# A change to a kernel

A Trainium2 kernel in raw Bass. Each change is traced through the code before it is run; then its result is given, and at the end why.

## The inputs

From the reference program:

~~~python
D_MODEL = 1024
BATCH = 1
SEQ = 256
DEPTH = 1
CHUNK = 64
SG_BLOCK = 128
A_WIDTH = 1024
A_GROUPS = 8
A_GROUP_DIM = A_WIDTH // A_GROUPS
B_WIDTH = 1024
B_GROUPS = 8
CONV_WIDTH = 3
D_FF = 4 * D_MODEL
N_BRANCHES = 2
EPS = 1e-6
IN_COLS = 2 * A_WIDTH + 3 * B_WIDTH + N_BRANCHES * D_MODEL
D_MIX = D_MODEL
D_MLSTM = D_MIX // 2
D_MOBA = D_MIX - D_MLSTM
MLSTM_HEADS = 4
MLSTM_HEAD_DIM = D_MLSTM // MLSTM_HEADS
MLSTM_CHUNK = 64
CONV_WIDTH_2 = 4
MOBA_HEADS = 8
MOBA_HEAD_DIM = D_MOBA // MOBA_HEADS
MOBA_BLOCK = 256
MOBA_TOPK = 3
MOBA_Q_CHUNK = 32
N_GROUPS = 4
EXPERTS_PER_GROUP = 8
N_EXPERTS = N_GROUPS * EXPERTS_PER_GROUP
EXPERT_TOPK = 2
D_EXPERT = 512
MOE_ROW_BLOCK = 256
IN_COLS_2 = 4 * D_MLSTM + 2 * MLSTM_HEADS + 3 * D_MOBA
_drawn_inputs = setup_inputs
def setup_inputs(seed=0):
    out = dict(first_inputs(seed))
    for name, value in second_inputs(seed + 1).items():
        if name != "x":
            out[name + "_2"] = value
    return out
def setup_inputs(seed=0):
    import zlib
    import numpy as np
    out = dict(_drawn_inputs(seed))
    spreads = {}
    factors = {'b_gate': 8.0,
     'b_ada_2': 2.906,
     'g_norm1_2': 8.0,
     'b_conv_2': 8.0,
     'g_mlstm_head_2': 8.0,
     'g_norm2_2': 5.031,
     'b_router_group_2': 8.0,
     'b_router_expert_2': 8.0,
     'g_final_2': 2.86}
    for name, (base, spread) in spreads.items():
        noise = np.random.default_rng([zlib.crc32(name.encode()), seed]).standard_normal(out[name].shape)
        drawn = base * np.exp(spread * noise) if base else spread * noise
        out[name] = __import__('jax').numpy.asarray(drawn.astype(out[name].dtype))
    for name, factor in factors.items():
        out[name] = (out[name] * factor).astype(out[name].dtype)
    return out
~~~

## The kernel

This version passes the check below. Parts that the changes do not touch are left out, as marked.

~~~python
import numpy as np
import concourse.bass as bass
from concourse import mybir
DT = mybir.dt
# ... lines 5 to 10 stand in the diff
EPS = 1e-6
D = 1024
BIG = 1.0e30
FAR = 4096.0
NE = 32
SLOTS = 64
NOV = 8
RAW = 6
RING = 3
# ... lines 20 to 41 left out
TURNED = {"x": 0, "a": 4, "z": 8, "b": 12, "m": 16, "f": 20, "x2": 24, "mix": 28, "x3": 30}
SPLIT = {"h": 0, "a": 8, "c": 12, "m": 16, "f": 20, "n": 28, "mx": 36}
X_AT = {"1": 0, "2": 4, "3": 8, "4": 12}
ST_AT = {"1": 0, "2": 2}
# ... lines 46 to 52 stand in the diff
OUT = {"ml0": 1, "av0": 2, "av1": 3, "ml1": 4}
ROWS = {4: 1, 5: 2}
class Half:
    def __init__(self, i, kind, src, chunks, info, nth, raw, before):
        self.i, self.kind, self.src, self.chunks, self.info = i, kind, src, chunks, info
        self.nth = nth
        self.raw, self.before = raw, before
# ... lines 60 to 66 left out
class Kit:
    def __init__(self, nc, A, out):
        self.A, self.out, self.nc = A, out, nc
        self.S = Sems(nc)
        self.bank = [nc.alloc_psum_tensor(f"bank{i}", [128, 512], F32) for i in range(8)]
# ... lines 72 to 74 left out
        def slot(name, k, shape, dt=F32, off=0):
            n = int(np.prod(shape[1:])) * 4
            assert off + n <= 8192, name
            return nc.alloc_sbuf_tensor_at(name, shape, dt, offset=slots + 8192 * k + off)
        def small(name, shape, dt=F32):
            n = (int(np.prod(shape[1:])) * 4 + 31) // 32 * 32
            t = nc.alloc_sbuf_tensor_at(name, shape, dt, offset=rest[0])
            rest[0] += n
            assert rest[0] <= 229360, name
            return t
        self.raw = [nc.alloc_sbuf_tensor_at(f"raw{i}", [128, 2048], F32, offset=base + 8192 * i) for i in range(RAW)]
        self.whi = [nc.alloc_sbuf_tensor_at(f"whi{i}", [128, 2048], F32R, offset=base + 8192 * (RAW + i))
                    for i in range(RING)]
        self.wlo = [nc.alloc_sbuf_tensor_at(f"wlo{i}", [128, 2048], F32R, offset=base + 8192 * (RAW + RING + i))
                    for i in range(RING)]
        self.cst = small("cst", [128, NCST])
        self.vec = small("vec", [128, NVEC])
        self.st = small("st", [128, 128])
        self.tab = small("tab", [128, 6, 2, 32])
        self.ovf = small("ovf", [128, 32], I32)
        self.sc = small("silu_c", [128, 8])
        self.ada_cols = small("ada_cols", [128, 32])
        self.a1 = small("a1", [128, 8])
        self.a2c = small("a2c", [128, 8])
        self.acol = small("acol", [128, 2, 4])
# ... lines 100 to 105 stand in the diff
        self.ow = small("ow", [128, 2, NOV])
        self.x = slot("x", 0, [128, 2, 1024])
        self.hh = slot("hh", 1, [128, 8, 256], F32R)
# ... lines 109 to 121 left out
        self.gate1b = slot("gate1b", 11, [128, 1024])
# ... lines 123 to 164 left out
        self.mix = slot("mix", 10, [128, 2, 1024])
        self.junk1 = slot("junk1", 1, [128, 128], F32, 4096)
        self.ghb = slot("ghb", 1, [128, 512], F32, 4608)
# ... lines 168 to 177 stand in the diff
        self.th = nc.alloc_sbuf_tensor_at("th", [128, 2, 1024], F32R, offset=base + 8192 * RAW)
        self.tl = nc.alloc_sbuf_tensor_at("tl", [128, 2, 1024], F32R, offset=base + 8192 * (RAW + RING))
        self.XT = nc.alloc_sbuf_tensor_at("XT", [128, 5, 8, SLOTS], F32, offset=slots)
# ... lines 181 to 195 left out
    def C(self, n, lo=0, hi=None, rows=slice(0, 128)):
        return self.cst[rows, CST[n] + lo:CST[n] + (CW[n] if hi is None else hi)]
    def V(self, n, k, rows=slice(0, 128)):
        return self.vec[rows, VEC[n] + k:VEC[n] + k + 1]
    def stat(self, k, n=1):
        return self.st[:, k:k + n]
    def order_weights(self):
        A, self.halves, self.of, n_ada = self.A, [], {"mm": [], "ada": []}, [0]
        self.piece_of, self.in_raw = {}, {}
        def add(kind, src, chunks, info=None):
# ... lines 206 to 253 left out
        part = {"gu": A["w_expert_gate_up_2"], "d": A["w_expert_down_2"]}
# ... lines 255 to 267 left out
    def expert_buffers(self, slot, base):
        S, n_mm = self.S, len(self.mm)
        self.ebuf = []
        def buffer(tensor, sem, before, *freed):
            self.ebuf.append((tensor, S[sem], before, freed))
# ... lines 273 to 278 stand in the diff
                    buffer(slot(f"es{k}", k, [128, 2048]), f"es{k}", 0, ("out_mm", OUT["ml1"]))
            else:
                h = self.in_raw[r]
                buffer(self.raw[r], f"raw{r}", h.loaded, ("lo", h.nth + 1))
        buffer(slot("es10", 10, [128, 2048]), "es10", 0, ("turned", TURNED["mix"] + 2))
        assert (n_mm - RING) % RING == 0
        for n in range(n_mm - RING + 1, n_mm):
            for k, side in enumerate(("whi", "wlo")):
                w = (n % RING) + RING * k
                t = self.nc.alloc_sbuf_tensor_at(f"e_{side}{n % RING}", [128, 2048], F32, offset=base + 8192 * (RAW + w))
# ... lines 289 to 295 stand in the diff
    def landed(self, h, c):
        return (self.S[f"first{c // 2}"], 16) if h.i == 0 else (self.S[f"raw{h.raw}"], h.loaded)
    def hidden(self, j):
# ... lines 299 to 305 left out
    def weights(self, i):
        return self.ebuf[i % len(self.ebuf)][0]
    def loaded(self, i):
        _, sem, before, _ = self.ebuf[i % len(self.ebuf)]
        return sem, before + 16 * (i // len(self.ebuf) + 1)
    def place_psum(self):
        S, self.at, self.before = self.S, {}, {}
        freed = [None] * 8
        def use(name, *places):
            self.at[name] = [self.bank[b] for b, _, _ in places]
            self.before[name] = [freed[b] for b, _, _ in places if freed[b] is not None]
            for b, sem, value in places:
                freed[b] = (S[sem], value)
# ... lines 319 to 401 left out
        use("av0", (2, "x_lo", SPLIT["mx"] + 1))
        use("av1", (3, "x_lo", SPLIT["mx"] + 2))
        use("ml1", (5, "mnum", 3), (4, "mnum", 4))
        use("shift", (0, "router", ROUTER["br"]))
# ... lines 406 to 418 stand in the diff
        def block_uses(base, n):
            p0 = base // 4
            for q in range(4):
                use(f"gat{p0}_{q}", ((2, 3, 1, 2)[q], f"xt{q % 2}", 4 * p0 + q // 2 * 2 + 2))
# ... lines 423 to 439 left out
def pe_program(e, K):
    S, raw, whi, wlo, bank, C = K.S, K.raw, K.whi, K.wlo, K.bank, K.C
    def free(use):
        for sem, value in K.before[use]:
            e.wait_ge(sem, value)
    def turn(use, src, k):
# ... lines 446 to 451 left out
        m.then_inc(S["turned"], 1)
# ... lines 453 to 464 left out
    def part(side, n, c):
        if n in PIECED and c < 3:
            e.wait_ge(S[f"{side}_p"], 3 * PIECED.index(n) + c + 1)
        elif n in PIECED or c == 0:
            e.wait_ge(S[side], n + 1)
    def dense_half(n, xh, xl, hf, banks, start, stop, ready=None, each=None):
        s = n % RING
        for c in range(4):
            k = 4 * hf + c
            part("hi", n, c)
            if ready:
                e.wait_ge(S["x_hi"], ready(k))
            for t in range(2):
                o = banks[t][:, :]
                a_h, a_l = xh[:, k, 128 * t:128 * t + 128], xl[:, k, 128 * t:128 * t + 128]
                r_h, r_l = whi[s][:, 512 * c:512 * c + 512], wlo[s][:, 512 * c:512 * c + 512]
                e.matmul(o, a_h, r_h, start=start and c == 0, stop=False)
                if t == 0:
                    part("lo", n, c)
                e.matmul(o, a_h, r_l, start=False, stop=False)
                if ready and t == 0:
                    e.wait_ge(S["x_lo"], ready(k))
                m = e.matmul(o, a_l, r_h, start=False, stop=stop and c == 3)
            if each and c < 2:
                each(c)
        m.then_inc(S["used"], 1)
    def dense(use, n, xh, xl, ready=None, mid=None):
# ... lines 492 to 496 left out
    def dense_turned(use, n, xh, xl, ready=None, mid=None, each=None):
# ... lines 498 to 523 left out
    for _ in range(4):
# ... lines 525 to 615 left out
    for g in range(1, 8):
# ... lines 617 to 620 left out
        ff2_half(g - 1, 0, 40 + 4 * g, (0, 1)).then_inc(S["used"], 1)
        ff2_half(g - 1, 1, 41 + 4 * g, (0, 1)).then_inc(S["used"], 1)
    e.wait_ge(S["zl"], 16)
    def turn_x2(t, ks):
        for k in ks:
# ... lines 626 to 628 left out
            if t:
                m.then_inc(S["turned"], 1)
    for t in range(2):
        for q in range(2):
            if t and q:
                for k in range(4):
                    free(f"x2T{k}")
                e.wait_ge(S["x"], X_AT["2"] + 2)
# ... lines 637 to 639 left out
            if t and q:
                m0.then_inc(S["used"], 1)
                m1.then_inc(S["used"], 1)
# ... lines 643 to 651 left out
    def last_rows():
        free("adar10")
        e.wait_ge(S["ada_st"], 8 * 11 + 8)
        for k in range(2):
# ... lines 656 to 665 stand in the diff
    e.wait_ge(S["x"], X_AT["2"] + 4)
    turn_x2(1, (2, 3))
    free("adac6")
    e.wait_ge(S["ada_st"], 8 * 9 + 8)
    last_cols((6, 7))
    free("Rb")
# ... lines 672 to 722 left out
    def att_turn(half):
        e.wait_ge(S["att"], 2 * half + 2)
        free(f"pt{half}")
        for i in range(12):
# ... lines 727 to 729 left out
            if i % 4 == 3:
                m.then_inc(S["pt_mm"], 1)
# ... lines 732 to 764 left out
    free("shift")
    e.wait_ge(S["router"], ROUTER["sum"])
    e.matmul(K.at["shift"][0][:, 0:36], C("ones"), K.wrq[:, :], start=True, stop=True).then_inc(S["shift_mm"], 1)
    def turn_h(t):
        free(f"mxT{t}")
        e.wait_ge(S["hm"], 4 * t + 4)
# ... lines 771 to 810 stand in the diff
            m.then_inc(S["route_mm"], 1)
    def keep_x(t, q):
        free(f"moe{2 * t + q}")
        return e.matmul(K.at[f"moe{2 * t + q}"][0][:, :], C("ident"), K.x[:, t, 512 * q:512 * q + 512], start=True,
                        stop=False, skip_group_check=True)
    last(0, 0)
    last(0, 1)
# ... lines 818 to 845 stand in the diff
            if p == 0 and q == 2:
                e.wait_ge(S["tl"], 3)
            b = K.at[f"gat{p}_{q}"][0]
            for c in range(2):
                o = 128 * (2 * q + c)
                for i, (src, t) in enumerate(((K.th, 0), (K.tl, 0), (K.th, 1), (K.tl, 1))):
# ... lines 852 to 856 left out
        def turn_p(p):
            free(f"turn{p}")
            e.wait_ge(S["PP"], 2 * (p // 2) + 2)
            if p == 0:
                e.wait_ge(S["rt"], RT["weights"])
# ... lines 862 to 893 left out
        def down(j, halves=(0, 1)):
# ... lines 895 to 970 left out
def act_program(e, K):
    S, raw, whi, bank, V, stat = K.S, K.raw, K.whi, K.bank, K.V, K.stat
# ... lines 973 to 987 left out
        e.activation(junk, src, ACT.Square, accum_out=stat(k)).then_inc(S["sq"], 1)
    def root(nth, k, w=2):
        e.wait_ge(S["ms"], nth)
        e.activation(stat(k, w), stat(k, w), ACT.Sqrt).then_inc(S["sd"], 1)
# ... lines 992 to 1007 left out
    for q in range(8):
# ... lines 1009 to 1011 left out
        e.activation(K.hh[:, q, :], K.at[f"xT{q % 4}"][0][:, 256 * (q // 4):256 * (q // 4) + 256], ACT.Copy,
                     scale=V("g_mix", q)).then_inc(S["x_hi"], 1)
# ... lines 1014 to 1023 left out
    def leave(use, p, dst, o, fn, done, scaled=True):
# ... lines 1025 to 1128 left out
    def f_hi(q):
        e.wait_ge(S["used"], 36)
        for k in (2 * q, 2 * q + 1):
            e.wait_ge(S["turned"], TURNED["f"] + k + 1)
            for c in range(2):
                e.activation(K.fh[:, 2 * k + c, :], K.at[f"fT{k}"][0][:, 256 * c:256 * c + 256], ACT.Copy,
                             scale=V("g_ff", 2 * k + c)).then_inc(S["x_hi"], 1)
# ... lines 1136 to 1207 left out
    def conv2(c0):
        e.wait_ge(S["gw_s"], 4)
        e.wait_ge(S["qT"], 2 if c0 == 0 else 4)
        for c in range(c0, c0 + 4):
            e.activation(K.qc[:, c, :], K.qT[:, c, :], ACT.Identity, scale=V("conv2", 24 + c),
                         bias=V("bconv2", c)).then_inc(S["conv0"], 1)
# ... lines 1214 to 1218 left out
    for s_ in range(2):
        e.wait_ge(S["pen"], 2)
        d = K.ET[:, :, s_, 128 * s_:256]
        e.activation(d, d, ACT.Exp, scale=-1.0).then_inc(S["et_e"], 1)
# ... lines 1223 to 1227 left out
    e.wait_ge(S["used"], 82)
# ... lines 1229 to 1235 left out
    for half in range(2):
        Sx = K.SX[half]
        e.wait_ge(S["mix_mm"], MIX["s"] + half + 1)
# ... lines 1239 to 1242 left out
    for half in range(2):
        Sx, k = K.SX[half], 72 + 28 * half
        e.wait_ge(S["mx"], 3 * half + 3)
        for hq in range(4):
            for t, o in ((0, slice(0, 128)), (1, slice(128, 384))):
                e.activation(Sx[:, hq, o], Sx[:, hq, o], ACT.Exp, bias=stat(k + 4 * t + hq), scale=ASC,
                             accum_out=stat(k + 8 + 4 * t + hq)).then_inc(S["exp"], 1)
    e.wait_ge(S["used"], 84)
    for t in range(2):
        e.activation(K.vmt[:, t, :, 0:128], K.at["VM"][t][:, :].rearrange("p (h d) -> p h d", h=4),
                     ACT.Copy).then_inc(S["vmt"], 1)
    hi(85)
# ... lines 1255 to 1261 stand in the diff
            i = 4 * t + h
            e.wait_ge(S["mnum"], 2 * t + h // 2 + 1)
            if i:
                e.wait_ge(S["sq"], 16 + i)
# ... lines 1266 to 1272 stand in the diff
    leave("OM", 42, K.omt, 0, ACT.Sigmoid, "omt", False)
    def mix_hi(k, n):
        e.wait_ge(S["out_mm"], OUT[f"av{k - 2}"])
        e.activation(K.mxh[:, 2 * k:2 * k + 2, :], two(K.at[f"av{k - 2}"][0]), ACT.Copy).then_inc(S["x_hi"], 1)
    def head_hi(t):
        e.wait_ge(S["turned"], TURNED["mix"] + 1 + t)
# ... lines 1279 to 1283 left out
    head_squares(1)
    root(6, 44, 4)
    root(7, 60, 4)
# ... lines 1287 to 1298 stand in the diff
                     K.at[f"x3T{t}{g}"][0][:, :].rearrange("p (c s) -> p c s", c=4), ACT.Copy).then_inc(S["h2T_a"], 1)
    def normed(t):
        e.wait_ge(S["rs"], 8 + t)
        e.wait_ge(S["used"], len(K.mm) - RING + 1)
        e.activation(K.th[:, t, :], K.x[:, t, :], ACT.Copy, scale=stat(4 * t)).then_inc(S["th"], 1)
    x3_squares(0, 0)
    x3_squares(0, 1)
    root(8, 0, 1)
    turned_x(0, 0)
    turned_x(0, 1)
# ... lines 1309 to 1322 stand in the diff
        e.wait_ge(S["rt"], RT["gap"])
        e.activation(rs[:, :, 8:9], rs[:, :, 8:9], ACT.Exp).then_inc(S["rx"], 1)
    def blocks(base, n):
# ... lines 1326 to 1353 left out
        def gathered(p, q):
# ... lines 1355 to 1357 left out
            for c in range(2):
                k = 2 * q + c
                for o, i, n in K.ring_of(p):
                    b = K.at[f"gat{p}_{q}"][0][:, 256 * c + SLOTS * i:256 * c + SLOTS * (i + n)]
                    m = e.activation(K.XT[:, o:o + n, k, :], b.rearrange("p (x s) -> p x s", x=n), ACT.Identity,
                                     scale=K.a2c[:, k:k + 1], bias=K.ada_cols[:, 16 + k:17 + k])
# ... lines 1364 to 1398 left out
    for t in range(2):
        e.wait_ge(S["comb" if t else "comb_t0"], NE)
        for n in range(2):
            if n:
                e.wait_ge(S["fin"], 2 * t + 1)
            e.activation(K.sqx[:, t, 512 * n:512 * n + 512], K.at[f"moe{2 * t + n}"][0][:, :], ACT.Square,
                         scale=1.0 / 32, accum_out=stat(8 * t + n)).then_inc(S["sq"], 1)
# ... lines 1406 to 1411 left out
def dve_program(e, K):
    S, raw, whi, wlo, bank, C, V, stat = K.S, K.raw, K.whi, K.wlo, K.bank, K.C, K.V, K.stat
# ... lines 1414 to 1448 left out
        e.tensor_scalar(stat(k, w), stat(k, w), 1.0 / n, EPS, ALU.mult, ALU.add).then_inc(S["ms"], 1)
# ... lines 1450 to 1541 left out
        e.tensor_tensor(K.cl[:, o, :], K.y[:, o, :], K.ch[:, o, :].bitcast(F32), ALU.subtract).then_inc(S["x_lo"], 1)
# ... lines 1543 to 1667 left out
    e.tensor_scalar(stat(28, 2), stat(28, 2), 1.0 / D, EPS * EPS, ALU.mult, ALU.add).then_inc(S["ms"], 1)
# ... lines 1669 to 1672 left out
        e.tensor_scalar(K.diag[:, t, :], C("ident"), stat(28 + t), None, ALU.mult).then_inc(S["diag"], 1)
    e.tensor_scalar(stat(24, 2), stat(24, 2), 1.0 / D, EPS, ALU.mult, ALU.add).then_inc(S["ms"], 1)
# ... lines 1675 to 1749 left out
    for s_ in range(2):
        d = K.ET[:, :, s_, 128 * s_:128 * s_ + 128]
        e.tensor_tensor(d, d, C("pen_st").unsqueeze(1).broadcast_to([128, 4, 128]), ALU.add).then_inc(S["pen"], 1)
# ... lines 1753 to 1759 left out
    for half in range(2):
        Sx, k = K.SX[half], 72 + 28 * half
        b = K.at[f"att{half}"]
        e.wait_ge(S["mix_mm"], MIX["s"] + half + 1)
        e.tensor_tensor(Sx[:, :, 0:128], b[0][:, :].rearrange("p (h s) -> p h s", h=4),
                        pen.broadcast_to([128, 4, 128]), ALU.add).then_inc(S["S_d"], 1)
        for q in range(2):
            e.wait_ge(S["S_a"], 2 * half + q + 1)
            e.tensor_tensor(Sx[:, 2 * q:2 * q + 2, 256:384],
                            b[1 + q][:, :].rearrange("p (h s) -> p h s", h=2)[:, :, 128:256],
                            pen.broadcast_to([128, 2, 128]), ALU.add).then_inc(S["S_d"], 1)
        e.wait_ge(S["S_d"], 3 * half + 3)
        e.tensor_reduce(stat(k, 4), Sx[:, :, 0:128], AX, ALU.max, negate=False).then_inc(S["mx"], 1)
        e.tensor_reduce(stat(k + 4, 4), Sx[:, :, 128:384], AX, ALU.max, negate=False).then_inc(S["mx"], 1)
        e.wait_ge(S["mx"], 3 * half + 2)
        e.tensor_scalar(stat(k, 8), stat(k, 8), -ASC, None, ALU.mult).then_inc(S["mx"], 1)
    e.wait_ge(S["et_e"], 2)
    for h in range(4):
        e.wait_ge(S["mix_mm"], MIX["m"] + h + 1)
# ... lines 1779 to 1782 left out
    for half in range(2):
# ... lines 1784 to 1787 left out
        for t, o in ((0, slice(0, 128)), (1, slice(128, 384))):
            e.tensor_tensor(Sx[:, :, o], Sx[:, :, o],
                            stat(k + 16 + 4 * t, 4).unsqueeze(2).broadcast_to([128, 4, o.stop - o.start]),
                            ALU.mult).then_inc(S["att"], 1)
# ... lines 1792 to 1801 stand in the diff
        e.wait_ge(S["out_mm"], OUT[f"ml{t}"])
        for n in range(2):
            if n:
                e.wait_ge(S["mden"], 4 * t + 2)
            for i in range(2):
                d, s_ = b[i][:, 0:258].rearrange("p (h d) -> p h d", h=2)[:, :, 128], stat(k + 2 * i, 2)
                if n:
                    ins = e.scalar_tensor_tensor(out=s_, in0=d, scalar=-1.0, in1=s_, op0=ALU.mult, op1=ALU.max)
                else:
                    ins = e.tensor_tensor(s_, d, K.ecol[:, t, 2 * i:2 * i + 2], ALU.max)
                ins.then_inc(S["mden"], 1)
# ... lines 1813 to 1815 left out
        for i in range(2):
            e.tensor_tensor(K.mix[:, t, 256 * i:256 * i + 256].rearrange("p (h d) -> p h d", h=2),
                            b[i][:, 0:258].rearrange("p (h d) -> p h d", h=2)[:, :, 0:128],
                            stat(k + 2 * i, 2).unsqueeze(2).broadcast_to([128, 2, 128]), ALU.mult).then_inc(S["mnum"], 1)
# ... lines 1820 to 1825 left out
    e.tensor_tensor(K.wrp[:, :, :], K.wr[:, :, :], K.ada_cols[:, 16:24].unsqueeze(2).broadcast_to([128, 8, 36]),
                    ALU.mult).then_inc(S["router"], 1)
    e.wait_ge(S["router"], ROUTER["sum"] - 1)
    e.tensor_reduce(K.wrq[:, :], K.wrp[:, :, :].rearrange("p c n -> p n c"), AX, ALU.add).then_inc(S["router"], 1)
    lo(87)
    e.scalar_tensor_tensor(out=K.a2c[:, :], in0=K.ada_cols[:, 24:32], scalar=1.0, in1=K.vec[:, VEC["g2"]:VEC["g2"] + 8],
                           op0=ALU.add, op1=ALU.mult).then_inc(S["router"], 1)
    e.wait_ge(S["router"], ROUTER["a2c"])
    def mix_lo(k, n):
        e.wait_ge(S["x_hi"], SPLIT["mx"] + n)
        e.tensor_tensor(K.mxl[:, 2 * k:2 * k + 2, :], two(K.at[f"av{k - 2}"][0]),
                        K.mxh[:, 2 * k:2 * k + 2, :].bitcast(F32), ALU.subtract).then_inc(S["x_lo"], 1)
# ... lines 1838 to 1841 left out
    for t in range(2):
        e.tensor_tensor(K.omt[:, t, :], K.omt[:, t, :], K.ghb[:, :], ALU.mult).then_inc(S["og"], 1)
        k = 44 + 16 * t
        e.wait_ge(S["sq"], 20 + 4 * t)
        e.tensor_scalar(stat(k, 4), stat(k, 4), 1.0 / 128, EPS, ALU.mult, ALU.add).then_inc(S["ms"], 1)
    e.tensor_tensor(K.wrs[:, :, :], K.wr[:, :, :], K.a2c[:, :].unsqueeze(2).broadcast_to([128, 8, 36]),
                    ALU.mult).then_inc(S["router"], 1)
    e.wait_ge(S["shift_mm"], 1)
    e.tensor_tensor(K.brb[:, :], K.brb[:, :], K.at["shift"][0][:, 0:36], ALU.add).then_inc(S["router"], 1)
    for t in range(2):
        k = 44 + 16 * t
        e.wait_ge(S["sd"], 6 + t)
        e.reciprocal(stat(k, 4), stat(k, 4)).then_inc(S["rs"], 1)
        e.wait_ge(S["rs"], 6 + t)
# ... lines 1856 to 1860 left out
    def head_lo(t):
        e.wait_ge(S["x_hi"], SPLIT["mx"] + 3 + t)
        e.tensor_tensor(K.mxl[:, 0:4, 128 * t:128 * t + 128],
                        K.at[f"mxT{t}"][0][:, :].rearrange("p (c s) -> p c s", c=4),
                        K.mxh[:, 0:4, 128 * t:128 * t + 128].bitcast(F32), ALU.subtract).then_inc(S["x_lo"], 1)
    lo(88)
# ... lines 1867 to 1887 stand in the diff
        e.wait_ge(S["rs"], 8 + t)
# ... lines 1889 to 1904 stand in the diff
    e.wait_ge(S["router"], ROUTER["br"])
    e.wait_ge(S["rs"], 9)
    for t in range(2):
        e.scalar_tensor_tensor(out=lg[:, t, :], in0=K.at["route"][0][:, 36 * t:36 * t + 36], scalar=stat(4 * t),
                               in1=K.brb[:, :], op0=ALU.mult, op1=ALU.add).then_inc(S["lg"], 1)
    e.wait_ge(S["lg"], 2)
    n_rt = [0]
    def step(ins):
        n_rt[0] += 1
        ins.then_inc(S["rt"], 1)
# ... lines 1915 to 1939 stand in the diff
    e.wait_ge(S["route_mm"], ROUTE["rank"] + 1)
    ranked = K.at["rank"][0][:, 0:64].rearrange("p (t n) -> p t n", t=2)
    def weigh(part):
        if part == 0:
# ... lines 1944 to 1950 stand in the diff
            step(e.reciprocal(rs[:, :, 9:10], rs[:, :, 9:10]))
            step(e.tensor_tensor(rs[:, :, 9:10], rs[:, :, 9:10], rs[:, :, 1:2], ALU.mult))
            step(e.tensor_tensor(rs[:, :, 8:9], rs[:, :, 8:9], rs[:, :, 9:10], ALU.mult))
            step(e.tensor_tensor(WT, WT, wide(rs[:, :, 9:10], 32), ALU.mult))
            step(e.tensor_tensor(T2, T2, wide(rs[:, :, 8:9], 32), ALU.mult))
            step(e.tensor_tensor(WT, WT, T2, ALU.add))
    e.memset(stat(32, 2), 1.0).then_inc(S["warm"], 1)
# ... lines 1958 to 1960 left out
    def counted(ins):
        n_cn[0] += 1
        ins.then_inc(S["cn"], 1)
# ... lines 1964 to 1988 left out
    def blocks(base, n, rank):
        def one_hots(p, rank=rank):
            if p > 0:
                e.wait_ge(S["turnP"], 2 * p)
            for t in range(2):
                src = rank[:, t, 4 * p - base:4 * p - base + 4].unsqueeze(2).broadcast_to([128, 4, SLOTS])
# ... lines 1995 to 2006 left out
        def middle(j):
            e.wait_ge(S["silu"], j + 1)
            last = K.hidden(j) is not K.HT
# ... lines 2010 to 2057 left out
    with e.If(count > 0):
# ... lines 2059 to 2061 left out
        hot = cnt[:, 5, :].unsqueeze(1).broadcast_to([128, 2, 32])
        counted(e.scalar_tensor_tensor(out=T0, in0=kb, scalar=float(SLOTS), in1=RK, op0=ALU.mult, op1=ALU.add))
        for j in range(NOV):
# ... lines 2065 to 2073 left out
            counted(e.tensor_tensor(T1, WT, hot, ALU.mult))
            counted(e.tensor_reduce(ow[:, :, j:j + 1], T1, AX, ALU.add))
        blocks(NE, NOV, ok)
        e.wait_ge(S["comb"], NE + NOV)
    e.wait_ge(S["comb_t0"], NE)
# ... lines 2079 to 2090 stand in the diff
        k = 8 * t
        e.wait_ge(S["sd"], 10 + t)
        e.reciprocal(stat(k), stat(k)).then_inc(S["rs"], 1)
        e.wait_ge(S["rs"], 10 + t)
# ... lines 2095 to 2105 left out
def pool_program(e, K):
    S, A = K.S, K.A
# ... lines 2108 to 2111 left out
        elif g in (8, 9):
            e.wait_ge(S["m"], 4)
        elif g in (6, 7):
# ... lines 2115 to 2126 left out
    e.dma_start(K.gvb[:, :], A["norm_v_g"].broadcast_to([128, 1024])).then_inc(S["l_ws"], 16)
    e.wait_ge(S["raw4"], 16)
    e.dma_start(K.bgb[:, :], A["b_gate"].broadcast_to([128, 2048])).then_inc(S["l_ws"], 16)
    e.wait_ge(S["raw5"], 16)
    e.dma_start(K.nfb[:, :], A["norm_final_g"].broadcast_to([128, 1024])).then_inc(S["l_ws"], 16)
# ... lines 2132 to 2140 left out
    e.wait_ge(S["used"], 72)
    e.memset(K.vmt[:, :, :, 128:129], 1.0).then_inc(S["gw_z"], 1)
    e.dma_start(K.ghb[:, :], A["g_mlstm_head_2"].broadcast_to([128, 512])).then_inc(S["l_late"], 16)
    e.dma_start(K.wr[:, :, 0:4], A["w_router_group_2"][0].rearrange("(c p) n -> p c n", p=128)).then_inc(S["l_late"], 16)
    e.dma_start(K.wr[:, :, 4:36], A["w_router_expert_2"][0].rearrange("(c p) n -> p c n", p=128)).then_inc(S["l_late"], 16)
    e.dma_start(K.brb[:, 0:4], A["b_router_group_2"].broadcast_to([128, 4])).then_inc(S["l_late"], 16)
    e.dma_start(K.brb[:, 4:36], A["b_router_expert_2"].broadcast_to([128, 32])).then_inc(S["l_late"], 16)
# ... lines 2148 to 2150 left out
    e.dma_start(K.Mb[:, :, :].rearrange("p h n -> p (h n)"),
                K.m_row.rearrange("h n -> (h n)").unsqueeze(0).broadcast_to([128, 1024])).then_inc(S["l_M"], 16)
def sp_program(e, K):
    S, A = K.S, K.A
    def load(h):
        o = h.before
        if h.i == 0:
            for c in range(2):
                e.dma_start(K.raw[0][:, 1024 * c:1024 * c + 1024].rearrange("p (c n) -> p c n", c=2),
                            h.src[:, 2 * c:2 * c + 2, :]).then_inc(S[f"first{c}"], 16)
            e.dma_start(K.cst[:, CW["ident"]:NCST], A["cst"][:, CW["ident"]:NCST]).then_inc(S["l_cst"], 16)
# ... lines 2162 to 2167 left out
        e.dma_start(K.raw[h.raw][:, :].rearrange("p (c n) -> p c n", c=h.chunks), h.src).then_inc(S[f"raw{h.raw}"], 16)
    def load_expert(i, src):
# ... lines 2170 to 2175 left out
        sem, _ = K.loaded(i)
        if i == K.n_static - 1:
            e.dma_start(K.weights(i)[:, 0:1024], src[:, 0:1024]).then_inc(S["first0"], 16)
            e.dma_start(K.weights(i)[:, 1024:2048], src[:, 1024:2048]).then_inc(sem, 16)
            return
        e.dma_start(K.weights(i)[:, :], src).then_inc(sem, 16)
    e.dma_start(K.cst[:, 0:CW["ident"]], A["cst"][:, 0:CW["ident"]]).then_inc(S["l_x0"], 16)
    e.dma_start(K.x[:, 0, :], A["x"][0, 0:128, :]).then_inc(S["l_x0"], 16)
# ... lines 2184 to 2190 stand in the diff
            load_expert(early[h.i], K.experts[early[h.i]][0])
    for i in range(len(early), K.n_static):
        load_expert(i, K.experts[i][0])
# ... lines 2194 to 2202 left out
    e.dma_start(K.gfb[:, :], A["g_final_2"].broadcast_to([128, 1024])).then_inc(S["l_gfb"], 16)
# ... lines 2204 to 2208 left out
    K = Kit(nc, A, out)
# ... lines 2210 to 2253 left out
def make(nc, arrays):
    A = {k: nc.dram_tensor(f"in_{k}", a.shape, F32, kind="ExternalInput").ap() for k, a in arrays.items()}
# ... lines 2256 to 2266 left out
~~~

## The check

Each version is built for the chip and then run in the instruction-level simulator with its race detector on. The run must end, and the outputs must be finite and agree with the reference within bounds. A version can fail by a data race, a semaphore race, a deadlock, NaN or inf, wrong values, a read of memory that it has not written, or a refusal by the build. The simulator fills memory that was never written with NaN and refuses most reads of bytes that still belong to an earlier tile.

## Change 1, to the kernel above

~~~diff
--- before.py
+++ after.py
@@ -5,6 +5,7 @@
 F32 = DT.float32
 F32R = DT.float32r
 I32 = DT.int32
+U32 = DT.uint32
 ACT = mybir.ActivationFunctionType
 ALU = mybir.AluOpType
 AX = mybir.AxisListType.X
@@ -46,7 +47,7 @@
 COUNTED = 25
 ROUTER = {"sum": 2, "a2c": 3, "wrs": 4, "br": 5}
 ROUTE = {"rank": 1, "over": 2}
-RT = {"max": 1, "tops": 5, "mask": 19, "rank": 20, "gap": 23, "weights": 30}
+RT = {"max": 1, "mask": 15, "rank": 16, "gap": 19, "weights": 26}
 CONV0 = {"1": 0, "2": 8}
 CONV = {"1": 0, "2": 16}
 MIX = {"s": 0, "m": 2}
@@ -100,6 +101,8 @@
         self.ecol = small("ecol", [128, 2, 4])
         self.lg = small("lg", [128, 2, 36])
         self.rs = small("rs", [128, 2, 16])
+        self.top = small("top", [128, 2, 8])
+        self.top_at = small("top_at", [128, 2, 8], U32)
         self.cnt = small("cnt", [128, 8, 32])
         self.wsl = small("wsl", [128, 4])
         self.ok = small("ok", [128, 2, NOV])
@@ -168,10 +171,10 @@
         self.wr = slot("wr", 1, [128, 8, 36], F32, 6656)
         self.brb = slot("brb", 1, [128, 36], F32, 7808)
         self.SX = [slot("S0", 4, [128, 4, 384]), slot("S1", 8, [128, 4, 384])]
-        self.PTt = [slot("PTt0", 3, [128, 4, 384]), slot("PTt1", 4, [128, 4, 384])]
+        self.PTt = [slot("PTt0", 4, [128, 4, 384]), slot("PTt1", 8, [128, 4, 384])]
         self.mxh = slot("mxh", 5, [128, 8, 256], F32R)
         self.mxl = slot("mxl", 6, [128, 8, 256], F32R)
-        self.gx = slot("gx", 3, [128, 2, 1024])
+        self.gx = slot("gx", 1, [128, 512], F32, 4608)
         self.junk4 = slot("junk4", 1, [128, 2, 512])
         self.wrs = slot("wrs", 11, [128, 8, 36], F32, 6144)
         self.h2T = slot("h2T", 8, [128, 8, 256])
@@ -273,6 +276,7 @@
         buffer(slot("es12", 12, [128, 2048]), "es12", 0)
         for r in (*range(RAW // 2, RAW), None, *range(RAW // 2)):
             if r is None:
+                buffer(slot("es3", 3, [128, 2048]), "es3", 0, ("mix_mm", MIX["s"] + 2))
                 buffer(slot("es7", 7, [128, 2048]), "es7", 0, ("mix_mm", MIX["m"] + 4))
                 buffer(slot("es4", 4, [128, 2048]), "es4", 0, ("out_mm", OUT["av1"]))
                 for k in (9, 2):
@@ -289,7 +293,6 @@
                 buffer(t, f"e_{side}{n % RING}", 0, ("used", n + 1))
         for k in (5, 6):
             buffer(slot(f"es{k}", k, [128, 2048]), f"es{k}", 0, ("used", n_mm))
-        buffer(slot("es3", 3, [128, 2048]), "es3", 0, ("x", X_AT["3"] + 4))
         buffer(slot("es8", 8, [128, 2048]), "es8", 0, ("route_mm", 1))
     def acc(self, g):
         return self.ada_acc[g - 4 if 6 <= g < 10 else g % 2]
@@ -406,13 +409,12 @@
         use("wo2_0", (6, "gx", 1), (7, "gx", 3))
         use("mxT0", (1, "x_lo", SPLIT["mx"] + 3))
         use("mxT1", (0, "x_lo", SPLIT["mx"] + 4))
-        use("wo2_1", (4, "gx", 2), (5, "gx", 4))
+        use("wo2_1", (4, "gx", 2), (5, "gx", 4), (3, "gx", 5))
         use("route", (2, "lg", 2))
-        use("x3T00", (3, "h2T_a", 1))
+        use("x3T00", (6, "h2T_a", 1))
         use("x3T01", (1, "h2T_a", 2))
         use("x3T10", (0, "h2T_a", 3))
-        use("x3T11", (6, "h2T_d", 1))
-        use("warm", (3, "h2T_a", 1))
+        use("x3T11", (4, "h2T_d", 1), (3, "h2T_d", 2))
         use("rank", (1, "rt", RT["rank"]))
         for k in range(4):
             use(f"moe{k}", (4 + k, "fin", k + 1))
@@ -656,10 +658,6 @@
             m = e.matmul(K.at["adar10"][0][64 * k:64 * k + 64, :], C("ones", 0, 64), K.acc(10 + k)[:, :], start=True,
                          stop=True)
         m.then_inc(S["ada_r"], 1)
-    def stay_busy(n, use, w=512):
-        free(use)
-        for _ in range(n):
-            e.matmul(K.at[use][0][:, 0:w], C("ident"), K.cst[:, 0:w], start=True, stop=True)
     e.wait_ge(S["x"], X_AT["2"] + 3)
     turn_x2(1, (0, 1))
     last_rows()
@@ -771,40 +769,62 @@
         for c in range(4):
             m = e.transpose(K.at[f"mxT{t}"][0][:, 128 * c:128 * c + 128], K.mix[:, t, 128 * c:128 * c + 128], C("ident"))
         m.then_inc(S["turned"], 1)
-    for g in range(2):
-        free(f"wo2_{g}")
-        dense_half(86 + g, K.mxh, K.mxl, 1, K.at[f"wo2_{g}"], True, False, (lambda k: SPLIT["mx"] + k // 2 - 1),
-                   turn_h if g else None)
-    def last(t, g, chunks=range(4)):
+    free("wo2_0")
+    dense_half(86, K.mxh, K.mxl, 1, K.at["wo2_0"], True, False, (lambda k: SPLIT["mx"] + k // 2 - 1))
+    quarters = [(0, K.at["wo2_1"][0], slice(0, 512)), (1, K.at["wo2_1"][1], slice(0, 256)),
+                (1, K.at["wo2_1"][2], slice(256, 512))]
+    free("wo2_1")
+    s = 87 % RING
+    for c in range(4):
+        part("hi", 87, c)
+        part("lo", 87, c)
+        e.wait_ge(S["x_lo"], SPLIT["mx"] + 2)
+        for t, b, w in quarters:
+            a_h, a_l = K.mxh[:, 4 + c, 128 * t:128 * t + 128], K.mxl[:, 4 + c, 128 * t:128 * t + 128]
+            r = slice(512 * c + w.start, 512 * c + w.stop)
+            e.matmul(b[:, w], a_h, whi[s][:, r], start=c == 0, stop=False)
+            e.matmul(b[:, w], a_h, wlo[s][:, r], start=False, stop=False)
+            m = e.matmul(b[:, w], a_l, whi[s][:, r], start=False, stop=False)
+        if c < 2:
+            turn_h(c)
+    m.then_inc(S["used"], 1)
+    def last(t, g, chunks=range(4), h=None):
         n = 88 + g
-        s, o = n % RING, K.at[f"wo2_{g}"][t][:, :]
+        w = slice(0, 512) if h is None else slice(256 * h, 256 * h + 256)
+        s, o = n % RING, K.at[f"wo2_{g}"][t + (h or 0)][:, w]
         e.wait_ge(S["hi"], n + 1)
         for c in chunks:
             e.wait_ge(S["x_lo"], SPLIT["mx"] + t + 3)
             a_h, a_l = K.mxh[:, c, 128 * t:128 * t + 128], K.mxl[:, c, 128 * t:128 * t + 128]
-            r_h, r_l = whi[s][:, 512 * c:512 * c + 512], wlo[s][:, 512 * c:512 * c + 512]
+            r = slice(512 * c + w.start, 512 * c + w.stop)
+            r_h, r_l = whi[s][:, r], wlo[s][:, r]
             e.matmul(o, a_h, r_h, start=False, stop=False)
             e.wait_ge(S["lo"], n + 1)
             e.matmul(o, a_h, r_l, start=False, stop=False)
             m = e.matmul(o, a_l, r_h, start=False, stop=c == 3)
         if chunks[-1] == 3:
-            m.then_inc(S["used" if t else "wo2"], 1)
-    def turn_x(t, g):
-        free(f"x3T{t}{g}")
-        e.wait_ge(S["x"], X_AT["3"] + 2 * t + g + 1)
-        for c in range(4):
-            m = e.transpose(K.at[f"x3T{t}{g}"][0][:, 128 * c:128 * c + 128],
+            m.then_inc(S["used" if t and h != 0 else "wo2"], 1)
+    def turn_x(t, g, h=None):
+        if h:
+            e.wait_ge(*K.before[f"x3T{t}{g}"][1])
+        elif h == 0:
+            e.wait_ge(*K.before[f"x3T{t}{g}"][0])
+        else:
+            free(f"x3T{t}{g}")
+        e.wait_ge(S["x"], X_AT["3"] + 2 * t + g + (h or 0) + 1)
+        for c in range(4) if h is None else (2 * h, 2 * h + 1):
+            m = e.transpose(K.at[f"x3T{t}{g}"][h or 0][:, 128 * c:128 * c + 128],
                             K.x[:, t, 512 * g + 128 * c:512 * g + 128 * c + 128], C("ident"))
         m.then_inc(S["turned"], 1)
     def route(t, g):
         if t == 0 and g == 0:
             free("route")
             e.wait_ge(S["router"], ROUTER["wrs"])
-        if t and g:
-            e.wait_ge(S["h2T_d"], 1)
-        else:
+        if not (t and g):
             e.wait_ge(S["h2T_a"], 2 * t + g + 1)
         for c in range(4 * g, 4 * g + 4):
+            if t and g and c % 2 == 0:
+                e.wait_ge(S["h2T_d"], c // 2 - 1)
             m = e.matmul(K.at["route"][0][:, 36 * t:36 * t + 36], K.h2T[:, c, 128 * t:128 * t + 128], K.wrs[:, c, :],
                          start=c == 0 and t == 0, stop=c == 7 and t == 1, skip_group_check=True)
         if t and g:
@@ -818,28 +838,27 @@
     last(1, 0)
     turn_x(0, 0)
     turn_x(0, 1)
-    last(1, 1, (0, 1))
+    last(1, 1, (0, 1), 0)
+    last(1, 1, (0, 1), 1)
     route(0, 0)
     turn_x(1, 0)
     route(0, 1)
-    last(1, 1, (2, 3))
+    last(1, 1, (2, 3), 0)
+    last(1, 1, (2, 3), 1)
     route(1, 0)
-    stay_busy(1, "warm")
-    turn_x(1, 1)
-    stay_busy(1, "warm", 256)
+    turn_x(1, 1, 0)
+    turn_x(1, 1, 1)
     route(1, 1)
     keep_x(0, 0)
     keep_x(0, 1)
     keep_x(1, 0)
     keep_x(1, 1)
-    stay_busy(2, "warm")
     MK = K.tab[:, 1, :, :]
     free("rank")
     e.wait_ge(S["rt"], RT["mask"])
     b = K.at["rank"][0]
     e.matmul(b[:, 0:64], C("lt"), MK.rearrange("p t n -> p (t n)"), start=True, stop=False, skip_group_check=True)
     e.matmul(b[:, 32:64], C("ones"), MK[:, 0, :], start=False, stop=True, skip_group_check=True).then_inc(S["route_mm"], 1)
-    stay_busy(1, "warm")
     def blocks(base, n, weight):
         def gather(p, q):
             free(f"gat{p}_{q}")
@@ -1255,7 +1274,7 @@
     def flat(half):
         return K.PTt[half][:, :, :].rearrange("p h s -> p (h s)")
     def probs_turned(half):
-        e.wait_ge(S["pt_mm"], 3 * half + 2)
+        e.wait_ge(S["pt_mm"], 3 * half + 3)
         e.activation(flat(half)[:, 512:1024], K.at[f"pt{half}"][1][:, :], ACT.Copy).then_inc(S["pt_a"], 1)
     def head_squares(t):
         for h in range(4):
@@ -1266,7 +1285,6 @@
             squares(K.mix[:, t, 128 * h:128 * h + 128], 44 + 16 * t + h, K.junk1[:, :])
     probs_turned(0)
     hi(86)
-    e.wait_ge(S["pt_mm"], 3)
     probs_turned(1)
     hi(87)
     head_squares(0)
@@ -1287,12 +1305,13 @@
     hi(89)
     head_hi(0)
     head_hi(1)
-    def x3_squares(t, g):
-        e.wait_ge(S["x"], X_AT["3"] + 2 * t + g + 1)
+    def x3_squares(t, g, h=None):
+        e.wait_ge(S["x"], X_AT["3"] + 2 * t + g + (h or 0) + 1)
         if t:
             e.wait_ge(S["sq"], 25 + g)
-        e.activation(K.junk4[:, g, :], K.x[:, t, 512 * g:512 * g + 512], ACT.Square, scale=1.0 / 32,
-                     accum_out=stat(4 * t + g)).then_inc(S["sq"], 1)
+        o, w = (0, 512) if h is None else (256 * h, 256)
+        e.activation(K.junk4[:, g, o:o + w], K.x[:, t, 512 * g + o:512 * g + o + w], ACT.Square, scale=1.0 / 32,
+                     accum_out=stat(4 * t + g + (h or 0))).then_inc(S["sq"], 1)
     def turned_x(t, g):
         e.wait_ge(S["turned"], TURNED["x3"] + 2 * t + g + 1)
         e.activation(K.h2T[:, 4 * g:4 * g + 4, 128 * t:128 * t + 128],
@@ -1309,14 +1328,16 @@
     x3_squares(1, 0)
     normed(0)
     turned_x(1, 0)
-    x3_squares(1, 1)
-    root(9, 4, 1)
+    x3_squares(1, 1, 0)
+    x3_squares(1, 1, 1)
+    e.wait_ge(S["ms"], 9)
+    e.wait_ge(S["sq"], 29)
+    e.activation(stat(4), stat(6), ACT.Sqrt, bias=stat(4)).then_inc(S["sd"], 1)
     normed(1)
     rs = K.rs
     e.wait_ge(S["rt"], RT["max"])
     e.activation(rs[:, :, 14:15], rs[:, :, 0:1], ACT.Copy, scale=-1.0).then_inc(S["rx"], 1)
     e.wait_ge(S["rx"], 1)
-    e.wait_ge(S["rt"], RT["tops"])
     for t in range(2):
         e.activation(rs[:, t, 8:12], K.lg[:, t, 0:4], ACT.Exp, bias=rs[:, t, 14:15]).then_inc(S["rx"], 1)
     def exp_gap():
@@ -1792,10 +1813,8 @@
     lo(85)
     def probs_turned(half):
         d = K.PTt[half][:, :, :].rearrange("p h s -> p (h s)")
+        e.wait_ge(S["pt_mm"], 3 * half + 3)
         for i in (0, 2):
-            e.wait_ge(S["pt_mm"], 3 * half + i + 1)
-            if half == 1:
-                e.wait_ge(S["pt_mm"], 3)
             e.tensor_copy(d[:, 512 * i:512 * i + 512], K.at[f"pt{half}"][i][:, :]).then_inc(S["pt_d"], 1)
     def heads(t):
         k, b = 40 + 16 * t, K.at[f"ml{t}"]
@@ -1867,21 +1886,25 @@
     head_lo(0)
     head_lo(1)
     lo(89)
-    def x3_out(t, g):
-        if t:
+    def x3_out(t, g, h=None):
+        if t and h != 0:
             e.wait_ge(S["used"], 89 + g)
         else:
-            e.wait_ge(S["wo2"], g + 1)
+            e.wait_ge(S["wo2"], 3 if t else g + 1)
         e.wait_ge(S["xn"], 2)
         e.wait_ge(S["ada_rows"], 2)
-        o, i = slice(512 * g, 512 * g + 512), 2 * t + g + 1
-        e.tensor_tensor(K.gx[:, t, o], K.at[f"wo2_{g}"][t][:, :], K.gate1b[:, o], ALU.mult).then_inc(S["gx"], 1)
+        p = slice(0, 512) if h is None else slice(256 * h, 256 * h + 256)
+        o, i = slice(512 * g + p.start, 512 * g + p.stop), 2 * t + g + (h or 0) + 1
+        if i > 1 and not h:
+            e.wait_ge(S["x"], X_AT["3"] + i - 1)
+        e.tensor_tensor(K.gx[:, p], K.at[f"wo2_{g}"][t + (h or 0)][:, p], K.gate1b[:, o], ALU.mult).then_inc(S["gx"], 1)
         e.wait_ge(S["gx"], i)
-        e.tensor_tensor(K.x[:, t, o], K.x[:, t, o], K.gx[:, t, o], ALU.add).then_inc(S["x"], 1)
+        e.tensor_tensor(K.x[:, t, o], K.x[:, t, o], K.gx[:, p], ALU.add).then_inc(S["x"], 1)
     def x3_rms(t):
         e.wait_ge(S["sq"], 26 + 2 * t)
         e.scalar_tensor_tensor(out=stat(4 * t), in0=stat(4 * t), scalar=EPS, in1=stat(4 * t + 1), op0=ALU.add,
                                op1=ALU.add).then_inc(S["ms"], 1)
+    def x3_root(t):
         e.wait_ge(S["sd"], 8 + t)
         e.reciprocal(stat(4 * t), stat(4 * t)).then_inc(S["rs"], 1)
     def normed_lo(t, o=slice(0, 1024)):
@@ -1889,16 +1912,22 @@
         e.wait_ge(S["th"], t + 1)
         e.scalar_tensor_tensor(out=K.tl[:, t, o], in0=K.x[:, t, o], scalar=stat(4 * t), in1=K.th[:, t, o].bitcast(F32),
                                op0=ALU.mult, op1=ALU.subtract).then_inc(S["tl"], 1)
+    e.memset(K.tab[:, 3, :, 0:1], -3.0e38).then_inc(S["router"], 1)
     x3_out(0, 0)
     x3_out(0, 1)
     x3_rms(0)
+    x3_root(0)
     x3_out(1, 0)
     normed_lo(0)
-    x3_out(1, 1)
-    e.wait_ge(S["turned"], TURNED["x3"] + 4)
-    e.tensor_copy(K.h2T[:, 4:8, 128:256],
-                  K.at["x3T11"][0][:, :].rearrange("p (c s) -> p c s", c=4)).then_inc(S["h2T_d"], 1)
+    x3_out(1, 1, 0)
+    x3_out(1, 1, 1)
     x3_rms(1)
+    for h in range(2):
+        e.wait_ge(S["turned"], TURNED["x3"] + 4 + h)
+        e.tensor_copy(K.h2T[:, 4 + 2 * h:6 + 2 * h, 128:256],
+                      K.at["x3T11"][h][:, 256 * h:256 * h + 256].rearrange("p (c s) -> p c s",
+                                                                           c=2)).then_inc(S["h2T_d"], 1)
+    x3_root(1)
     lg, rs = K.lg, K.rs
     WT, MK, RK, T0, T1, T2 = (K.tab[:, k, :, :] for k in range(6))
     e.wait_ge(S["route_mm"], 1)
@@ -1915,25 +1944,34 @@
         e.wait_ge(S["rt"], n_rt[0])
     def wide(ap, n):
         return ap.broadcast_to([128, 2, n])
-    def first_max(src, n, top, hot, tmp, op=ALU.is_equal):
-        io = C("iota32", 0, n).unsqueeze(1).broadcast_to([128, 2, n])
-        step(e.tensor_reduce(top, src, AX, ALU.max))
-        step(e.tensor_tensor(tmp, src, wide(top, n), ALU.is_lt))
-        step(e.scalar_tensor_tensor(out=tmp, in0=tmp, scalar=FAR, in1=io, op0=ALU.mult, op1=ALU.add))
-        step(e.tensor_reduce(rs[:, :, 15:16], tmp, AX, ALU.min))
-        step(e.tensor_tensor(hot, io, wide(rs[:, :, 15:16], n), op))
-    G, E_ = lg[:, :, 0:4], lg[:, :, 4:36]
-    first_max(G, 4, rs[:, :, 0:1], rs[:, :, 4:8], rs[:, :, 8:12], ALU.not_equal)
+    def issue(ins):
+        n_rt[0] += 1
+        ins.then_inc(S["rt"], 1)
+        return n_rt[0]
+    G, E_, top, at = lg[:, :, 0:4], lg[:, :, 4:36], K.top, K.top_at
+    io = C("iota32").unsqueeze(1).broadcast_to([128, 2, 32])
+    below, behind = T2[:, :, 0:4], T2[:, :, 8:12]
+    issue(e.tensor_reduce(rs[:, :, 0:1], G, AX, ALU.max))
     for t in range(2):
-        e.scalar_tensor_tensor(out=T1[:, t, :].rearrange("p (g n) -> p g n", g=4),
-                               in0=rs[:, t, 4:8].unsqueeze(2).broadcast_to([128, 4, 8]), scalar=-BIG,
-                               in1=E_[:, t, :].rearrange("p (g n) -> p g n", g=4), op0=ALU.mult,
-                               op1=ALU.add).then_inc(S["rt"], 1)
-    n_rt[0] += 2
-    e.wait_ge(S["rt"], n_rt[0])
-    first_max(T1, 32, rs[:, :, 2:3], WT, T0)
-    step(e.scalar_tensor_tensor(out=T1, in0=WT, scalar=-2 * BIG, in1=T1, op0=ALU.mult, op1=ALU.add))
-    first_max(T1, 32, rs[:, :, 3:4], T2, T0)
+        issue(e.tensor_tensor_scan(T0[:, t, 1:5], lg[:, t, 0:4], lg[:, t, 0:4], -3.0e38, ALU.max, ALU.max))
+    e.wait_ge(S["rt"], 1)
+    issue(e.tensor_tensor(below, G, wide(rs[:, :, 0:1], 4), ALU.is_lt))
+    e.wait_ge(S["rt"], 3)
+    step(e.tensor_tensor(behind, T0[:, :, 0:4], wide(rs[:, :, 0:1], 4), ALU.is_ge))
+    step(e.tensor_tensor(rs[:, :, 4:8], below, behind, ALU.max))
+    for t in range(2):
+        issue(e.scalar_tensor_tensor(out=T1[:, t, :].rearrange("p (g n) -> p g n", g=4),
+                                     in0=rs[:, t, 4:8].unsqueeze(2).broadcast_to([128, 4, 8]), scalar=-BIG,
+                                     in1=E_[:, t, :].rearrange("p (g n) -> p g n", g=4), op0=ALU.mult, op1=ALU.add))
+    for t in range(2):
+        e.wait_ge(S["rt"], 7 + t)
+        issue(e.max(top[:, t, :], T1[:, t, :]))
+    for t in range(2):
+        e.wait_ge(S["rt"], 9 + t)
+        issue(e.max_index(at[:, t, :], top[:, t, :], T1[:, t, :]))
+    e.wait_ge(S["rt"], 12)
+    issue(e.tensor_tensor(WT, io, wide(at[:, :, 0:1], 32), ALU.is_equal))
+    step(e.tensor_tensor(T2, io, wide(at[:, :, 1:2], 32), ALU.is_equal))
     step(e.tensor_tensor(MK, WT, T2, ALU.add))
     assert n_rt[0] == RT["mask"]
     normed_lo(1, slice(0, 512))
@@ -1944,7 +1982,7 @@
             e.wait_ge(S["rx"], 3)
             step(e.tensor_reduce(rs[:, :, 1:2], rs[:, :, 8:12], AX, ALU.add))
             step(e.reciprocal(rs[:, :, 1:2], rs[:, :, 1:2]))
-            step(e.tensor_tensor(rs[:, :, 8:9], rs[:, :, 3:4], rs[:, :, 2:3], ALU.subtract))
+            step(e.tensor_tensor(rs[:, :, 8:9], top[:, :, 1:2], top[:, :, 0:1], ALU.subtract))
         else:
             e.wait_ge(S["rx"], 4)
             step(e.tensor_scalar(rs[:, :, 9:10], rs[:, :, 8:9], 1.0, None, ALU.add))
@@ -2079,12 +2117,12 @@
     e.wait_ge(S["l_gfb"], 16)
     def gained(t, n):
         if n == 0:
-            e.wait_ge(S["sq"], 29 + 2 * t)
+            e.wait_ge(S["sq"], 30 + 2 * t)
         e.tensor_tensor(K.fin[:, t, 512 * n:512 * n + 512], K.at[f"moe{2 * t + n}"][0][:, :],
                         K.gfb[:, 512 * n:512 * n + 512], ALU.mult).then_inc(S["fin"], 1)
     def mean(t):
         k = 8 * t
-        e.wait_ge(S["sq"], 30 + 2 * t)
+        e.wait_ge(S["sq"], 31 + 2 * t)
         e.scalar_tensor_tensor(out=stat(k), in0=stat(k), scalar=EPS, in1=stat(k + 1), op0=ALU.add,
                                op1=ALU.add).then_inc(S["ms"], 1)
     def scaled(t):
@@ -2184,7 +2222,8 @@
     e.dma_start(K.x[:, 1, :], A["x"][0, 128:256, :]).then_inc(S["l_x1"], 16)
     e.dma_start(K.vec[:, :], A["vecs"]).then_inc(S["l_vec"], 16)
     early = {LATE + 2 + k: k for k in range(4)}
-    early[len(K.halves) - 2] = 4
+    early[len(K.halves) - 4] = 4
+    early[len(K.halves) - 2] = 5
     for h in K.halves:
         load(h)
         if h.i in early:
~~~

### Trace

1. The hunks, in order.
- Header: `U32`; `RT` becomes max 1, mask 15, rank 16, gap 19, weights 26, and `tops` goes.
- Kit: small tiles `top`, `top_at`. `PTt` moves from slots 3/4 to 4/8; `gx` becomes [128,512] at slot 1 offset 4608.
- Expert buffers: `es3` moves to index 4, freed by `mix_mm` 2.
- PSUM: `wo2_1` takes banks 4, 5, 3; `x3T00` bank 6; `x3T11` banks 4, 3; `warm` goes.
- PE: `stay_busy` goes; half 87 is written out; `last`, `turn_x`, `route` split the last tile into 256-column halves.
- ACT: later `pt_mm` waits; split squares; a Sqrt with bias; the `tops` wait goes.
- DVE: later `pt_mm` waits; split `x3_out`; `x3_root`; two h2T copies; new top-2 with scan, `max`, `max_index`.
- Final `sq` waits rise by one; SP gains an early load.

2. `rt` by hand: group max 1, scans 2 and 3, `below` 4, `behind` 5, mask of groups 6, T1 halves 7 and 8, `max` 9 and 10, `max_index` 11 and 12, WT 13, T2 14, MK 15. This equals `RT["mask"]`. Rank gives 16, the three `step`s of part 0 give 19, the seven of part 1 give 26. The waits 7+t, 9+t and 12 name the right producers.

3. Does the new group mask choose the first maximum? The scan puts the inclusive prefix max in `T0[:, t, 1:5]`, so `T0[:, :, 0:4]` is the exclusive one with -3.0e38 in column 0. `below` marks values under the maximum, `behind` marks those after an earlier maximum; their max is 1 everywhere but the first maximum. Multiplied by -BIG this masks the other groups. The surviving group has 8 experts, so the two best are real values.

4. Who writes T0 column 0? `K.tab[:, 3, :, 0:1]` is T0, index 3 of WT, MK, RK, T0. The memset precedes `x3_out(0, 0)` on DVE. No wait asks for `router` 6, and `ROUTER["br"]` is 5. Is that an open read-after-write? The Trainium skill's Vector page says the pipeline drain alone does not make an adjacent same-engine read safe, but that a semaphore or one intervening op does. Many DVE ops lie between, and waits such as `gx` 1 and `rt` 3 on later DVE ops complete first; the queue is strict FIFO by the TensorE page. The extra increment follows number 5 on the same engine, so it cannot stand in for it. Closed, with some residue in how the detector credits in-order completion.

5. Operands: `max` reads 32 fp32 elements and writes 8; `max_index` takes those 8 and writes uint32. The `is_equal` with `at` mixes uint32 and fp32; the Vector page says integers are converted, exact below 2^24, and indices stay below 32. WT and T2 read `at` after `rt` 12. T2 is overwritten at 14 while `below`/`behind` were read by 6, which `step` waited for.

6. Does ACT lose something with `tops`? It guarded `rs[:, :, 8:12]`, formerly the scratch of `first_max`. The scratch is now in T2, and DVE touches `rs` 8:12 next in `weigh` after `rx` 3. ACT reads `rs` 0 after `rt` 1. Closed.

7. PSUM for `wo2_1`. Half 87 writes bank 4 for t=0, bank 5 columns 0:256 and bank 3 columns 256:512 for t=1, each with start at c=0 and its own bank, so no `first_mm` clears another group. Bank 3 was `av1`, freed by `x_lo` mx+2, which half 86 already needs at k=6 (`k // 2 - 1` = 2). `turn_h` still follows c=0 and c=1. The last c=3 matmul gives `used`, one per half as before.

8. `last(1, 1, ..)`: h=0 uses place 1 (bank 5) and h=1 place 2 (bank 3). Final chunks: h=0 increments `wo2` to 3, h=1 `used` to 90. `x3_out(1,1,0)` waits `wo2` 3, `x3_out(1,1,1)` waits `used` 90, `x3_out(1,0)` waits 89. `gx` values run 1, 2, 3, 4, 5; the places say bank 6:1, 7:3, 4:2, 5:4, 3:5. All agree, and while DVE reads bank 5 the PE writes bank 3, so no collision.

9. `x3T11`: `before` holds (gx,2) for bank 4 and (gx,5) for bank 3, and `turn_x` picks [0] or [1]. `x` waits 16 and 17, `turned` reaches 34 and 35, DVE waits 30+4+h. It reads `at[h]` columns 256h..256h+256 into h2T chunks 4,5 then 6,7. `route` waits `h2T_d` 1 at c=4 and 2 at c=6. `x3T00` in bank 6 waits gx 1. `moe0` waits `h2T_d` 1, `moe1` gx 4, `moe2` `h2T_a` 1, `moe3` gx 3; bank 3's gather inherits `h2T_d` 2.

10. `gx` reuse: bytes 4608 to 6656 of slot 1, exactly those of `ghb`, ending where `wr` starts. `ghb` was last read in the printed lines by DVE's `omt` multiply, which DVE's own wait for `rs` 6, on a later DVE op, covers before `x3_out`. Trips i=2, 3, 4 wait `x` 12+i-1. Trip 5 has h=1 and skips the wait; its columns 256:512 were last read by add 3, which trip 4's wait for `x` 15 covers. Closed.

11. Norm: squares give `sq` 25, 26, 27, 28, 29 with stats 0, 1, 4, 5, 6. `x3_rms(1)` waits 28 and sums 4 and 5 with EPS, giving `ms` 9. ACT waits `ms` 9 and `sq` 29, then takes sqrt(stat6+stat4), `sd` 9; `x3_root(1)` inverts it to `rs` 9. The junk4 halves are disjoint and wait 26. The final squares are 30, 31, 32, 33, matching 30+2t and 31+2t.

12. Cycle among engines? DVE's `normed_lo(0)` waits `th` 1, which ACT gives after `x3_squares(1, 0)`, needing `x` 15 already issued by DVE. DVE's wait for `turned` 35 needs `x` 17, issued before. ACT's Sqrt needs `ms` 9, issued before those copies. No cycle.

13. PTt over SX: PTt0 is S0's slot 4, PTt1 is S1's slot 8, same size. Could a copy overwrite scores still being transposed? ACT and DVE both wait `3 * half + 3`, when all 12 transposes of that half are done. The three banks of one half are distinct, so holding the copies back does not block `att_turn` within the half. `es4` waits out_mm 3, after av0 and av1 read PTt0. h2T in slot 8 is written after `turned` 31, which the in-order PE reaches after av1.

14. `es3`: the load waits `mix_mm` 2, the last score increment. Slot 3's former PTt0 and gx are gone; its earlier tenant stands in left-out lines, so whether its last reader is a score matmul cannot be read. The list order is es12, raw3, raw4, raw5, es3, es7, and `early[len-4]=4`, `early[len-2]=5` match it. Does SP stall behind a half that `mix_mm` 2 needs? Only three halves remain behind it, and the last four mm halves are the output projection 86 to 89, which follows the scores; if those are the final halves, no cycle forms.

15. Removed `stay_busy` took only its own free wait on bank 3; printed calls are all gone. The new tiles add 128 bytes.

16. No printed line yields a fault. The riskiest new access is the DMA into slot 3, closed as far as printed by `("mix_mm", MIX["s"] + 2)`; next is T0's memset, closed by the later DVE waits. The forecast is a pass, with the remaining risk in the unseen tenants of slots 3 and 8.

Verdict before the run: it passes the check (chance of passing: 77 in 100).

### Result

The version passed the check. It also gave the right result on a Trainium2 chip.

## Why change 1 passed

A near version failed with a data race:

~~~text
PsumBankConflict: PSUM bank conflict (core 0): PE WRITE(bank4) and the earlier DVE READ(bank4) both use PSUM bank 4, partitions 0-31, and nothing orders them: the earlier instruction is DVE instruction #501 and engine PE is only synchronized with DVE instructions through #499.
Prior Instruction I-4114 : DVE TensorCopy wait:S[turned]>=34 out=[dt.float32@h2T_161_set+1152:[[2048, 128], [256, 2], [1, 128]]] in=[dt.float32@bank4_set:[[512, 128], [1, 256]]]  update:S[h2T_d]++1
[cut]
~~~

From that version to this one:

~~~diff
--- before.py
+++ after.py
@@ -415,5 +415,5 @@
         use("x3T01", (1, "h2T_a", 2))
         use("x3T10", (0, "h2T_a", 3))
-        use("x3T11", (4, "h2T_d", 2))
+        use("x3T11", (4, "h2T_d", 1), (3, "h2T_d", 2))
         use("rank", (1, "rt", RT["rank"]))
         for k in range(4):
@@ -806,9 +806,13 @@
             m.then_inc(S["used" if t and h != 0 else "wo2"], 1)
     def turn_x(t, g, h=None):
-        if not h:
+        if h:
+            e.wait_ge(*K.before[f"x3T{t}{g}"][1])
+        elif h == 0:
+            e.wait_ge(*K.before[f"x3T{t}{g}"][0])
+        else:
             free(f"x3T{t}{g}")
         e.wait_ge(S["x"], X_AT["3"] + 2 * t + g + (h or 0) + 1)
         for c in range(4) if h is None else (2 * h, 2 * h + 1):
-            m = e.transpose(K.at[f"x3T{t}{g}"][0][:, 128 * c:128 * c + 128],
+            m = e.transpose(K.at[f"x3T{t}{g}"][h or 0][:, 128 * c:128 * c + 128],
                             K.x[:, t, 512 * g + 128 * c:512 * g + 128 * c + 128], C("ident"))
         m.then_inc(S["turned"], 1)
@@ -1922,5 +1926,5 @@
         e.wait_ge(S["turned"], TURNED["x3"] + 4 + h)
         e.tensor_copy(K.h2T[:, 4 + 2 * h:6 + 2 * h, 128:256],
-                      K.at["x3T11"][0][:, 256 * h:256 * h + 256].rearrange("p (c s) -> p c s",
+                      K.at["x3T11"][h][:, 256 * h:256 * h + 256].rearrange("p (c s) -> p c s",
                                                                            c=2)).then_inc(S["h2T_d"], 1)
     x3_root(1)
@@ -2114,10 +2118,10 @@
     def gained(t, n):
         if n == 0:
-            e.wait_ge(S["sq"], 29 + 2 * t)
+            e.wait_ge(S["sq"], 30 + 2 * t)
         e.tensor_tensor(K.fin[:, t, 512 * n:512 * n + 512], K.at[f"moe{2 * t + n}"][0][:, :],
                         K.gfb[:, 512 * n:512 * n + 512], ALU.mult).then_inc(S["fin"], 1)
     def mean(t):
         k = 8 * t
-        e.wait_ge(S["sq"], 30 + 2 * t)
+        e.wait_ge(S["sq"], 31 + 2 * t)
         e.scalar_tensor_tensor(out=stat(k), in0=stat(k), scalar=EPS, in1=stat(k + 1), op0=ALU.add,
                                op1=ALU.add).then_inc(S["ms"], 1)
~~~

The easiest place to break is the last x3 tile, now transposed in two halves. DVE starts its first `tensor_copy` at `turned` 34, while the PE, which has no `h2T_d` wait before `turn_x(1, 1, 1)`, goes on to the second half.

The near version kept both halves in bank 4: `use("x3T11", (4, "h2T_d", 2))` and `K.at[...][0]`. Its message names I-4114, the copy that waits `turned` >= 34 and reads 256 columns of bank 4. The PE write is not identified. It is likely the second half's transposes, since `moe0` there waits for `h2T_d` 2. Different columns do not help: the Trainium skill's PSUM page makes the conflict one of bank and 32-partition quadrant.

Here `(3, "h2T_d", 2)`, `K.at[f"x3T{t}{g}"][h or 0]` and `K.at["x3T11"][h]` send the second half to bank 3. Before it, `K.before[...][1]` waits for `gx` 5, the last DVE read of bank 3. `moe0` reuses bank 4 only after `h2T_d` 1.

The trace in hindsight. The forecast was right. Step 9 was decisive: it places the halves in banks 4 and 3, but it checks counts and never states that DVE reads one while the PE writes the other.

False numbers, as `X_AT["3"]` is 8:
- Step 9, "`x` waits 16 and 17": 12 and 13.
- Step 10, "wait `x` 12+i-1": 8+i-1; "wait for `x` 15": 11.
- Step 12, "needing `x` 15" and "needs `x` 17": 11 and 13.

The orders argued from them still hold.

Steps 13 and 14 rest partly on left-out lines: the old tenants of slots 3 and 8, and the place of halves 86 to 89. The result settles those doubts, and the T0 memset doubt of step 4, for the checker. Step 16 named slot 3 as the riskiest, not bank 4.

To carry over. When a PSUM tile is split by columns so that one engine reads the first part while the PE writes the second, check that the parts lie in different banks, or that a wait separates the accesses; disjoint columns in one bank are not enough.
